# A change to a kernel

A Trainium2 kernel in raw Bass. Each change is traced through the code before it is run; then its result is given, and at the end why.

## The inputs

From the reference program:

~~~python
D_MODEL = 1024
BATCH = 1
SEQ = 512
DEPTH = 2
HEAD_DIM = 64
BLOCK = 128
ROPE_THETA = 10000.0
EPS = 1e-6
FOX_HEADS = 8
DSA_HEADS = 8
IDX_HEADS = 4
IDX_DIM = 64
DSA_TOPK_MAX = 256
RET_HEADS = 8
SWA_Q_HEADS = 8
SWA_KV_HEADS = 2
SWA_WINDOW = 128
N_BRANCH = 4
BRANCH_WIDTH = 8 * HEAD_DIM
D_FF = 2816
CONV_WIDTH = 3
COL_SIZES = (
    FOX_HEADS * HEAD_DIM, FOX_HEADS * HEAD_DIM, FOX_HEADS * HEAD_DIM, FOX_HEADS,
    DSA_HEADS * HEAD_DIM, HEAD_DIM, HEAD_DIM, IDX_HEADS * IDX_DIM, IDX_DIM, IDX_HEADS,
    RET_HEADS * HEAD_DIM, RET_HEADS * HEAD_DIM, RET_HEADS * HEAD_DIM, RET_HEADS * HEAD_DIM,
    SWA_Q_HEADS * HEAD_DIM, SWA_KV_HEADS * HEAD_DIM, SWA_KV_HEADS * HEAD_DIM,
    N_BRANCH * D_MODEL,
)
N_IN = sum(COL_SIZES)
DEPTH_2 = 1
GRID_W = 64
CTX_LEN = 256
MIX_W = D_MODEL
F_GROUPS = 4
F_DIM = D_MODEL // 8
FOURIER_W = F_GROUPS * F_DIM
GDN_HEADS = 4
GDN_DK = D_MODEL // 8
GDN_DV = D_MODEL // 8
QK_W = GDN_HEADS * GDN_DK
V_W = GDN_HEADS * GDN_DV
def setup_inputs(seed=0):
    out = dict(first_inputs(seed))
    for name, value in second_inputs(seed + 1).items():
        if name != "x":
            out[name + "_2"] = value
    return out
def setup_inputs(seed=0):
    import zlib
    import numpy as np
    out = dict(_drawn_inputs(seed))
    spreads = {}
    factors = {'ret_norm': 4.931,
     'attn_sinks': 35.136,
     'conv_b': 4.493,
     'ctx_2': 4.5,
     'c_ctx_2': 8.0,
     'g_gdn_2': 2.889,
     'forget_bias': 34.28,
     'ffn_norm': 3.412}
    for name, (base, spread) in spreads.items():
        noise = np.random.default_rng([zlib.crc32(name.encode()), seed]).standard_normal(out[name].shape)
        drawn = base * np.exp(spread * noise) if base else spread * noise
        out[name] = __import__('jax').numpy.asarray(drawn.astype(out[name].dtype))
    for name, factor in factors.items():
        out[name] = (out[name] * factor).astype(out[name].dtype)
    return out
~~~

## The kernel

This version passes the check below. Parts that the changes do not touch are left out, as marked.

~~~python
from contextlib import ExitStack
import numpy as np
import concourse.bass as bass
from concourse import mybir
F32 = mybir.dt.float32
F32R = mybir.dt.float32r
ALU = mybir.AluOpType
ACT = mybir.ActivationFunctionType
AX_X = mybir.AxisListType.X
P = 128
D_MODEL, SEQ, DEPTH = 1024, 512, 2
KC = D_MODEL // P
TB = SEQ // P
HEAD_DIM, HEADS, IDX_HEADS, N_BRANCH = 64, 8, 4, 4
PAIRS = HEADS // 2
D_FF = 2816
FC = D_FF // P
# ... lines 18 to 33 left out
GH, GD, CHUNK = 4, 128, 64
XB = (SEQ + CTX) // P
# ... lines 36 to 42 left out
MERGE_ITEM = (0, 0, 3, 3)
ADA_ITEM = (1, 2, 4)
SLOTS = 6
HI_SLOTS = 3
FFN_ITEMS = 3 * FC
HIDDEN_OPEN = 2
OPEN = 1
BANKS = 2
PV_LAG, TR_LAG = 3, 2
STEPS = 2 * TB
GATES_FIRST = {"A": 0, "B": 5, "D": 5}
# ... lines 54 to 56 left out
DECAY_ITEM = 6
# ... lines 58 to 72 left out
class Plan:
    def __init__(self):
        self.item_base, self.out_base, self.slot_base, self.bank_base, self.items = {}, {}, {}, {}, {}
        for table in (LAYER, TAIL):
            n = m = 0
            slot, bank = [0] * SLOTS, [0] * BANKS
# ... lines 79 to 91 left out
        self.slack, done = {}, {}
# ... lines 93 to 101 left out
    def item(self, name, layer, turn, j):
        return layer * self.layer_items + turn * self.items[name] + (self.item_base[name] + j)
    def slot_free(self, name, layer, turn, j, later):
        return self.result(name, layer, turn, 0) + (OPEN - self.slack[name, j, later])
    def done(self, name, layer, turn, j):
        return self.result(name, layer, turn, j) + (OPEN + 1)
    def landed(self, name, layer, turn, j):
        s = j % SLOTS
        per = len(range(s, self.items[name], SLOTS))
        return s, (layer * (16 * self.layer_slot[s]) + turn * (16 * per)
                   + 16 * (self.slot_base[name][s] + j // SLOTS + 1))
# ... lines 113 to 119 left out
PLAN = Plan()
# ... lines 121 to 124 left out
    at = 0
# ... lines 126 to 137 left out
CONST_N = sum(CONSTS.values())
def build_program(nc, x_in, stream, small_in, const_in, ctx_in, out):
    with ExitStack() as ctx:
# ... lines 141 to 144 left out
        def sem(name):
            return ctx.enter_context(nc.semaphore(name))
        xT = sb("xT", [P, KC, SEQ])
        hT = sb("hT", [P, KC, SEQ])
        wide = sb("wide", [P, 58, SEQ])
        gates = wide[:, 0:32, :]
        yT = wide[:, 32:48, :]
        ring = sb("ring", [P, SLOTS, KC * P])
        small = sb("small_sb", [P, SMALL_N])
        const = sb("const_sb", [P, CONST_N])
# ... lines 155 to 158 left out
        swapped, swapped_sin = wide[:, 56, :], wide[:, 57, :]
        def same_place(name, at, shape, dtype=F32R):
            return nc.alloc_sbuf_tensor_at(f"{name}_{at}_as_{dtype}", shape, dtype, offset=place[name] + at * SEQ * 4)
        hT_lo = same_place("hT", 0, [P, KC, SEQ])
        ring_lo = same_place("ring", 0, [P, SLOTS, KC * P])
# ... lines 164 to 166 left out
        ring_hi = same_place("wide", 52, [P, HI_SLOTS, KC * P])
# ... lines 168 to 187 left out
        cos, sin, ident, causal, before, tri, barred, upto, chunk_ones, levels = (
            const[:, CONST_AT[k]:CONST_AT[k] + CONSTS[k]] for k in CONSTS)
# ... lines 190 to 211 left out
        def over_rope(n):
# ... lines 213 to 215 left out
            return const[:, at:at + n]
        SC = 2 * XB * GH
        abt = over_rope(XB * 16)
        zz, gg, beta, half_beta, gcum, egc, ed, bs, bg, eqs = (over_rope(SC) for _ in range(10))
# ... lines 220 to 224 left out
        osum, oscale = over_rope(TB * GH), over_rope(TB * GH)
        minus_half = sb("minus_half", [P, 8 * XB])
# ... lines 227 to 229 left out
        dense = psum("dense", [P, BANKS, SEQ])
        scores = psum("scores", [P, 2, SEQ])
        turned = psum("turned", [P, 2, SEQ])
# ... lines 233 to 239 stand in the diff
        evacuated = [sem(f"dense_evacuated{b}") for b in range(BANKS)]
        s_init = sem("init_done")
        squared, square_used, norm_root, norm_inv, h_ready = (
            sem("squared"), sem("square_used"), sem("norm_root"), sem("norm_inv"), sem("h_ready"))
        swap_ready, swap_mul, rope_done = sem("swap_ready"), sem("swap_mul"), sem("rope_done")
        f_dve, f_act, f_bcast, f_copied = (sem("f_dve"), sem("f_act"), sem("f_bcast"), sem("f_copied"))
        dots_ready, relu_ready, score_step, topk_step = (
            sem("dots_ready"), sem("relu_ready"), sem("score_step"), sem("topk_step"))
        scores_ready, logits_ready, negmax_ready, probs_ready, turned_ready, turned_copied, pv_done = (
            sem("scores_ready"), sem("logits_ready"), sem("negmax_ready"), sem("probs_ready"),
            sem("turned_ready"), sem("turned_copied"), sem("pv_done"))
        settled = sem("wait_taken")
        biased = sem("scores_biased")
        y_sum, y_inv, y_norm, y_turned, y_stored = (
            sem("y_sum"), sem("y_inv"), sem("y_norm"), sem("y_turned"), sem("y_stored"))
        st_ready, st_decayed, rv_done, gc_tanh = (
            sem("st_ready"), sem("st_decayed"), sem("rv_done"), sem("gc_tanh"))
        gn_step, gn_pow, yc_norm, yc_turned, yc_stored = (
            sem("gn_step"), sem("gn_pow"), sem("yc_norm"), sem("yc_turned"), sem("yc_stored"))
        merge_add, masks_ready = sem("merge_add"), sem("masks_ready")
        s_io, cond_step, mod_step, h_scaled, x_added = (
            sem("ctx_landed_out_stored"), sem("cond_step"), sem("mod_step"), sem("h_scaled"), sem("x_added"))
        ab_step, ab_act, ab_sums, l2_squared, l2_used, l2_sums, l2_var, l2_ready = (
            sem("ab_step"), sem("ab_act"), sem("ab_sums"), sem("l2_squared"), sem("l2_used"), sem("l2_sums"),
            sem("l2_var"), sem("l2_ready"))
        cq_taps, cq_tanh, cq_done, cq_conv, z_tanh, z_done = (
            sem("cq_taps"), sem("cq_tanh"), sem("cq_done"), sem("cq_conv"), sem("z_tanh"), sem("z_done"))
        v_turned, v_stored, k_turned, k_scaled, kh_turned, kh_stored = (
            sem("v_turned"), sem("v_stored"), sem("k_turned"), sem("k_scaled"), sem("kh_turned"), sem("kh_stored"))
        two = lambda name: (sem(name + "_fwd"), sem(name + "_bwd"))
        u_row, u_diff, u_decay, u_kk, u_a, u_qk, u_x, u_xt, u_attn, u_t0, u_t, u_tt, u_ttc = (
            two(n) for n in ("u_row", "u_diff", "u_decay", "u_kk", "u_a", "u_qk", "u_x", "u_xt", "u_attn", "u_t0",
                             "u_t", "u_tt", "u_ttc"))
        u_as, u_z, u_zc, u_upd, u_lvl, u_kv, u_wu, u_w, u_u = (
# ... lines 274 to 283 stand in the diff
        ATT = ("A", "B", "D")
        ROPES = 4 + 4 + 1 + 4 + 8
        ROPE_BASE = {"pre": 0, "B": 4, "Dkv": 8, "D": 9, "C": 13}
        DOTS = (TB - 1) * IDX_HEADS
        TOPK_ROUNDS = TOPK // 8
        assert 2 * TOPK_ROUNDS == PAIRS * STEPS
        TOPK_STEPS = 2 * TOPK_ROUNDS * (TB - 1) + 2 * (TB - 1) + 1
# ... lines 291 to 312 left out
        def per_head(cols):
            return cols.unsqueeze(2).broadcast_to((cols.shape[0], GH, GD))
# ... lines 315 to 323 left out
        def seen(n, i=-1):
            return 2 * (n - FIRST_L) + i + 1
# ... lines 326 to 331 stand in the diff
            return QK_SCALE if name == "D" else 1.0
        @block.sync
        def _(sp):
            for freed in (dense_done, swap_mul, rope_done, y_stored, yc_stored, yc_norm, up_gate,
                          merge_add, cq_done, z_done, weights_used, *evacuated):
                sp.sem_inc(freed, OPEN)
# ... lines 338 to 340 left out
            sp.dma_start(const[:], const_in).then_inc(s_const, 16)
            def load(name, l, c, later=False):
                for j in range(PLAN.items[name]):
                    s, _ = PLAN.landed(name, l, c, j)
                    at = sp.snap(PLAN.item(name, l, c, j))
                    free = sp.snap(PLAN.slot_free(name, l, c, j, later))
                    if name in ("C", "merge"):
                        decays = sp.snap(l * PAIRS + (c + OPEN if name == "C" else PAIRS + OPEN))
# ... lines 349 to 351 left out
                    sp.wait_ge(dense_done, free)
                    sp.dma_start(ring[:, s:s + 1, :], stream[bass.ds(at, 1)].rearrange("a p n -> p a n")
                                 ).then_inc(landed[s], 16)
# ... lines 355 to 361 left out
            for name, turns, items, _ in TAIL:
                if name == "qkv":
                    sp.wait_ge(dense_done, PLAN.done("down", DEPTH - 1, 1, 3))
# ... lines 365 to 375 left out
        def _(pe):
# ... lines 377 to 383 left out
            def part(name, l, c, j, out_j, k, token_major=False, cols=P):
                s, b = j % SLOTS, out_j % BANKS
                if k == 0:
                    open_bank(name, l, c, out_j)
                    pe.wait_ge(landed[s], PLAN.landed(name, l, c, j)[1])
# ... lines 389 to 396 left out
                if k == KC - 1:
                    last.then_inc(dense_done, 1)
            def product(name, l, c, j, token_major=False, cols=P):
                for k in range(KC):
                    part(name, l, c, j, j, k, token_major, cols)
            def gate_parts(name, l, c, first, done, n):
                for m in range(done, done + n):
                    part(name, l, c, first + m // KC, first + m // KC, m % KC)
            def norm_stats(name, l, number, n=SEQ):
                b = open_bank(name, l, 0, 0)
                for k in range(KC):
# ... lines 408 to 410 left out
                    last.then_inc(square_used if k < KC - 1 else dense_done, 1)
            def three_passes(b, w_lo, w_hi, x_lo, x_hi, first, final):
                nc.tensor.matmul(dense[:, b, :], w_hi, x_hi, start=first, stop=False)
# ... lines 414 to 420 stand in the diff
                        for k in range(KC):
# ... lines 422 to 432 stand in the diff
                            item, m = divmod(j * FC + k, KC)
                            if m == 0:
                                pe.wait_ge(weights_lo, weights_no(name, l, c, item) + 1)
# ... lines 436 to 442 stand in the diff
                        last.then_inc(dense_done, 1)
            def pre(l):
                pe.wait_ge(s_const, 16)
                pe.wait_ge(masks_ready, l + 1)
                for k in range(KC):
                    pe.wait_ge(h_ready, l * (2 * KC) + (k + 1))
                    part("pre", l, 0, 0, 0, k, token_major=True, cols=TOK_COLS)
# ... lines 450 to 452 left out
                for h in range(HEADS):
                    if h >= 2:
                        pe.wait_ge(f_copied, l * HEADS + (h - 1))
                    for j in range(TB):
# ... lines 457 to 461 left out
                pe.wait_ge(rope_done, rope_no("pre", l, 0, 3) + OPEN)
# ... lines 463 to 473 left out
            def attention(name, l, c):
# ... lines 475 to 486 left out
                done = GATES_FIRST[name]
                gate_parts(name, l, c, first_gate, 0, done)
                if name != "A":
                    pe.wait_ge(rope_done, rope_no(name, l, c) + (OPEN + 1))
# ... lines 491 to 542 left out
            def retention(l, c):
# ... lines 544 to 547 left out
                done = 0
# ... lines 549 to 579 left out
            with pe.Fori(0, DEPTH) as l:
# ... lines 581 to 596 left out
                with pe.Fori(0, KC) as d:
                    for n in range(N_BRANCH):
                        b = open_bank("merge", l, d, n)
                        s, count = PLAN.landed("merge", l, d, MERGE_ITEM[n])
# ... lines 601 to 606 left out
                        if n < ADA_T:
                            s, count = PLAN.landed("merge", l, d, ADA_ITEM[n])
# ... lines 609 to 836 left out
            for t in range(TB):
                pe.wait_ge(p_dve, P_MEANS + t + 1)
# ... lines 839 to 845 stand in the diff
            with pe.Fori(0, KC // 2) as c:
                for j in range(2):
                    b = open_bank("out2", L, c, j)
                    pe.wait_ge(landed[j], PLAN.landed("out2", L, c, j)[1])
                    for k in range(KC):
                        last = nc.tensor.matmul(dense[:, b, :], ring[:, j, k * P:(k + 1) * P], yT[:, k, :],
                                                start=(k == 0), stop=(k == KC - 1))
                    last.then_inc(dense_done, 1)
            norm_stats("norm3", L, N_3)
            norm_stats("norm4", L, N_4)
            up("up2", L)
            down("down2", L)
            norm_stats("norm5", L, N_5)
        @block.scalar
        def _(act):
            def result_in(name, l, c, j):
                act.wait_ge(dense_done, PLAN.done(name, l, c, j))
# ... lines 863 to 873 left out
            def swap(name, l, c, j, r):
                b, _ = result_in(name, l, c, j)
                act.wait_ge(swap_mul, r + OPEN)
# ... lines 877 to 880 left out
            def copy(name, l, c, j, dst, scale=1.0, cols=P, blocks=TB):
                b, _ = result_in(name, l, c, j)
# ... lines 883 to 887 left out
                nc.scalar.activation(dst, src, ACT.Copy, scale=scale).then_inc(evacuated[b], 1)
            def gate(name, l, c, j, g):
                at = act.snap(gate_index(name, c) + g)
                b, _ = result_in(name, l, c, j)
# ... lines 892 to 958 left out
            def retention(l, c):
# ... lines 960 to 963 left out
                b, _ = result_in("C", l, c, 3)
# ... lines 965 to 972 left out
            with act.Fori(0, DEPTH) as l:
# ... lines 974 to 986 left out
                with act.Fori(0, FC // 2) as c:
                    for half in range(2):
                        F = act.snap(l * FC + c * 2 + half)
                        act.wait_ge(hidden_ready, F + (HIDDEN_OPEN - 1))
                        for j in range(2):
                            b, _ = result_in("up", l, c, 2 * half + j)
# ... lines 993 to 997 left out
                        _, held = PLAN.bank("up", l, c, 2 * half)
# ... lines 999 to 1009 left out
            with act.Fori(0, 4) as c3:
                for third in range(3):
# ... lines 1012 to 1014 left out
                    for j, (lo, n) in enumerate(((0, SEQ), (SEQ, CTX))):
                        b, _ = result_in("qkv", L, c3, 2 * third + j)
# ... lines 1017 to 1023 left out
                    nc.scalar.activation(tanh, cv[:, bass.ds(c, 1), :], ACT.Tanh, scale=0.5).then_inc(cq_tanh, 1)
            with act.Fori(0, 4) as c:
                b, _ = result_in("uz", L, c, 0)
                settle(act)
                nc.scalar.activation(yT[:, bass.ds(c, 1), :], dense[:, b:b + 1, :], ACT.Copy).then_inc(evacuated[b], 1)
                act.wait_ge(z_done, c + OPEN)
                b, _ = result_in("uz", L, c, 1)
# ... lines 1031 to 1040 left out
            for cc in range(8):
                if cc >= 2:
                    act.wait_ge(l2_used, cc - 1)
                sq = (probs, probsT)[cc % 2][:].rearrange("p a n -> p (a n)")
                nc.scalar.activation(sq[:, 0:XB * P], cv[:, cc, :], ACT.Square).then_inc(l2_squared, 1)
            for r in range(2):
                b, _ = result_in("four", L, 0, r)
                nc.scalar.activation((wc, ws)[r], dense[:, b, :], ACT.Copy, scale=FFT_SCALE).then_inc(evacuated[b], 1)
# ... lines 1049 to 1058 left out
            for t in range(XB):
                act.wait_ge(v_turned, t + 1)
                nc.scalar.activation(vtok[:, t, :], bankB[t % 2], ACT.Copy).then_inc(v_stored, 1)
            for t in range(XB):
                act.wait_ge(kh_turned, t + 1)
                nc.scalar.activation(khT[:, t, :], bankC[t % 2], ACT.Copy).then_inc(kh_stored, 1)
            for n in range(UNITS):
# ... lines 1066 to 1069 left out
                if isl:
                    for d in range(2):
                        act.wait_ge(u_xt[d], n - FIRST_L + 1)
                        nc.scalar.activation(W2["attnT"][d], bankC[d], ACT.Copy).then_inc(u_attn[d], 1)
                for d in range(2):
                    act.wait_ge(u_tt[d], n + 1)
                    nc.scalar.activation(W2["TT"][d], bankB[d], ACT.Copy).then_inc(u_ttc[d], 1)
                for lev in range(1, LEVELS):
                    for d in range(2):
                        act.wait_ge(u_z[d], n * (LEVELS - 1) + lev)
                        nc.scalar.activation(W2["Z"][d], bankB[d], ACT.Copy).then_inc(u_zc[d], 1)
                for d in range(2):
                    act.wait_ge(u_wu[d], n + 1)
                    nc.scalar.activation(W2["wT"][d], bankA[d], ACT.Copy).then_inc(u_w[d], 1)
            for t in range(TB):
                d = int(t < 2)
                act.wait_ge(c_o3[d], 4)
                nc.scalar.activation(SQ4[t], o2[t], ACT.Square).then_inc(p_sq, 1)
            with act.Fori(0, KC // 2) as c:
                for j in range(2):
                    at = act.snap(c * 2 + j)
                    b, _ = result_in("out2", L, c, j)
                    settle(act)
                    nc.scalar.activation(hT[:, bass.ds(at, 1), :], dense[:, b:b + 1, :], ACT.Copy
                                         ).then_inc(evacuated[b], 1)
# ... lines 1095 to 1118 stand in the diff
            with act.Fori(0, 2) as c:
                for j in range(4):
                    at = act.snap(c * 4 + j)
                    b, _ = result_in("down2", L, c, j)
                    settle(act)
                    nc.scalar.activation(hT[:, bass.ds(at, 1), :], dense[:, b:b + 1, :], ACT.Copy, scale=0.5
# ... lines 1125 to 1127 left out
        def _(dve):
            def result_in(name, l, c, j):
                dve.wait_ge(dense_done, PLAN.done(name, l, c, j))
                return PLAN.bank(name, l, c, j)
            def norm(name, l, number, gain, dst, src=xT, n=SEQ, sem=h_ready):
# ... lines 1133 to 1135 left out
                dve.wait_ge(norm_root, number + 1)
                nc.vector.reciprocal(Y[:, 0:n], gC[:, 0:n]).then_inc(norm_inv, 1)
                dve.wait_ge(norm_inv, number + 1)
# ... lines 1139 to 1149 stand in the diff
                        dve.wait_ge(h_ready, ready + (k + 1))
                        nc.vector.tensor_copy(hT_hi[:, k, :], hT[:, k, :]).then_inc(h_hi, 1)
                    if k % 2:
# ... lines 1153 to 1160 stand in the diff
                here = bass.ds(f, 1)
                dve.wait_ge(up_gate, done + OPEN)
                nc.vector.tensor_tensor(hidden[:, here, :], probsT[:, 1:2, :], other[half].rearrange("p (a n) -> p a n", a=1),
                                        ALU.mult).then_inc(hidden_ready, 1)
                dve.wait_ge(hidden_ready, done + HIDDEN_OPEN)
                nc.vector.tensor_copy(hidden_hi[:, here, :], hidden[:, here, :]).then_inc(hidden_hi_ready, 1)
# ... lines 1167 to 1188 stand in the diff
                nc.vector.tensor_tensor(dst, dense[:, b, :], cos, ALU.mult).then_inc(evacuated[b], 1)
                dve.wait_ge(evacuated[b], held + 1)
                dve.wait_ge(swap_mul, r + (OPEN + 1))
                nc.vector.tensor_tensor(dst, dst, swapped_sin[:], ALU.add).then_inc(rope_done, 1)
            def pre(l):
                b, held = PLAN.bank("pre", l, 0, 0)
                dve.wait_ge(evacuated[b], held + 1)
                z = logf[:, 0, :].rearrange("p (t h) -> p t h", t=TB)
                at = dve.snap(l * HEADS + SMALL["forget_bias"])
                bias = small[:, bass.ds(at, HEADS)].unsqueeze(1).broadcast_to((P, TB, HEADS))
# ... lines 1199 to 1204 left out
                nc.vector.scalar_tensor_tensor(out=logf[:, 3, :], in0=logf[:, 0, :], scalar=0.0,
                                               in1=logf[:, 2, :], op0=ALU.min, op1=ALU.subtract).then_inc(f_dve, 1)
# ... lines 1207 to 1234 left out
            def topk_part(l, c, s):
                for i in range(1, TB):
                    work = sel[:, SEL + i, 0:(i + 1) * P]
                    dve.wait_ge(topk_step, l * TOPK_STEPS + c * (STEPS * (TB - 1)) + (TB + s * (TB - 1) + i - (TB - 1)))
# ... lines 1239 to 1244 left out
            def topk_mask(l):
                dve.wait_ge(topk_step, (l + 1) * TOPK_STEPS - (TB - 1))
# ... lines 1247 to 1297 left out
            def retention(l, c):
# ... lines 1299 to 1305 left out
                slot, count = PLAN.landed("C", l, c, DECAY_ITEM)
# ... lines 1307 to 1320 left out
                nc.vector.tensor_tensor(by_head(Y), by_head(O), bcast(mean), ALU.subtract).then_inc(gn_step, 1)
# ... lines 1322 to 1346 left out
            nc.vector.memset(minus_half[:], -0.5).then_inc(s_init, 1)
# ... lines 1348 to 1354 left out
            with dve.Fori(0, DEPTH) as l:
# ... lines 1356 to 1358 left out
                nc.vector.tensor_copy(masks[:], const[:, at:at + 3 * P]).then_inc(masks_ready, 1)
# ... lines 1360 to 1370 left out
                for b in range(BANKS):
                    dve.wait_ge(evacuated[b], held_before("merge", l, b))
                settle(dve)
                with dve.Fori(0, KC) as d:
                    for n in range(N_BRANCH):
                        b, held = result_in("merge", l, d, n)
                        g = dve.snap(d + KC * n)
                        tmp = hT[:, bass.ds(d, 1), :] if n == 0 else (Y if n % 2 else gC)[:].rearrange("p (a n) -> p a n", a=1)
                        nc.vector.scalar_tensor_tensor(out=tmp, in0=gates[:, bass.ds(g, 1), :], scalar=1.0,
# ... lines 1380 to 1382 left out
                        if n:
                            dve.wait_ge(merge_add, l * (3 * KC) + d * 3 + (n - 1 + OPEN))
                            nc.vector.tensor_tensor(hT[:, bass.ds(d, 1), :], hT[:, bass.ds(d, 1), :], tmp, ALU.add
                                                    ).then_inc(merge_add, 1)
                bias = small[:, bass.ds(l * ADA_L + SMALL["b_ada"], ADA_L)].unsqueeze(2).broadcast_to((P, ADA_L, 2))
                nc.vector.tensor_tensor(mod[:, bass.ds(l * (2 * ADA_L), 2 * ADA_L)].rearrange("p (s w) -> p s w", w=2),
                                        Yt[:, 0:2 * ADA_L].rearrange("p (s w) -> p s w", w=2), bias, ALU.add
                                        ).then_inc(mod_step, 1)
                with dve.Fori(0, KC // 2) as c:
                    for j in range(2):
                        b, held = result_in("out", l, c, j)
# ... lines 1394 to 1401 stand in the diff
                with dve.Fori(0, FC // 2) as c:
                    for half in range(2):
# ... lines 1404 to 1410 stand in the diff
                                u = (side_a, side_b)[j][half][:, shift:SEQ]
                                nc.vector.scalar_tensor_tensor(out=u, in0=dense[:, b, 0:SEQ - shift],
                                                               scalar=small[:, bass.ds(at + tap, 1)], in1=u,
                                                               op0=ALU.mult, op1=ALU.add).then_inc(done, 1)
# ... lines 1415 to 1423 left out
                def add_down(c, j):
                    b, held = result_in("down", l, c, j)
# ... lines 1426 to 1432 stand in the diff
            m4 = mod[:].rearrange("p (s k w) -> p s k w", s=6, w=2)
            dve.wait_ge(mod_step, DEPTH)
# ... lines 1435 to 1451 left out
            norm("normX", L, N_X, lambda k: gain[:, 1, k:k + 1], hctx, src=xc, n=CTX, sem=h_scaled)
            shifted(N_X, hctx, 0, 1, CTX, 0)
            norm("normL", L, N_L, lambda k: gain[:, 0, k:k + 1], hx, sem=h_scaled)
# ... lines 1455 to 1484 left out
            dve.wait_ge(evacuated[0], PLAN.bank("ab", L, 0, 0)[1] + 1)
# ... lines 1486 to 1502 left out
            dve.wait_ge(l2_sums, 1)
# ... lines 1504 to 1527 left out
            for n in range(UNITS):
# ... lines 1529 to 1559 left out
                for d, b in both:
                    dve.wait_ge(u_t0[d], n + 1)
                    nc.vector.tensor_tensor(heads(W2["T"][d]), ident.unsqueeze(1).broadcast_to((P, GH, P)),
                                            heads(W2["A_level"][d]), ALU.subtract).then_inc(u_t[d], 1)
                for lev in range(1, LEVELS):
                    for d, b in both:
# ... lines 1566 to 1568 left out
                        nc.vector.tensor_tensor(W2["TT"][d], W2["TT"][d], bankC[d], ALU.subtract).then_inc(u_lvl[d], 1)
# ... lines 1570 to 1595 left out
                                                    ).then_inc(c_o2[d], 1)
            for t in range(TB):
                dve.wait_ge(p_sq, t + 1)
# ... lines 1599 to 1615 stand in the diff
            norm("norm4", L, N_4, lambda k: gain[:, 3, k:k + 1], hT, sem=h_scaled)
            shifted(N_4, hT, 3, 0, SEQ, 2 * KC)
# ... lines 1618 to 1621 left out
            with dve.Fori(0, FC // 2) as c:
                for half in range(2):
                    f = dve.snap(c * 2 + half)
                    b, held = result_in("up2", L, c, 2 * half + 1)
                    at = dve.snap(f * 9 + SMALL["dwc"])
                    dve.wait_ge(taps, f + (2 * DEPTH * FC + 1))
                    dve.wait_ge(evacuated[b], held + 1)
                    for m, (dy, dx) in enumerate(others):
                        r0, r1, c0, c1 = max(0, -dy), rows8 - max(0, dy), max(0, -dx), GRID_W - max(0, dx)
                        u = grid(side_b[half])[:, r0:r1, c0:c1]
                        v = grid(grid_in[half])[:, r0 + dy:r1 + dy, c0 + dx:c1 + dx]
                        if m:
                            dve.wait_ge(conv_step, f * 8 + (2 * DEPTH * FC + m))
                        nc.vector.scalar_tensor_tensor(out=u, in0=v,
                                                       scalar=small[:, bass.ds(at + (3 * (dy + 1) + dx + 1), 1)],
                                                       in1=u, op0=ALU.mult, op1=ALU.add
                                                       ).then_inc(conv_step, 1)
                    dve.wait_ge(up_tanh, f + (DEPTH * FC + 1))
                    nc.vector.scalar_tensor_tensor(out=probsT[:, 1, :], in0=probsT[:, 0, :], scalar=1.0,
# ... lines 1641 to 1648 stand in the diff
        def _(pool):
            def swap_sin(r):
# ... lines 1651 to 1678 stand in the diff
                with pool.Fori(0, ROPES - 2 * PAIRS) as r:
                    swap_sin(l * ROPES + r)
                with pool.Fori(0, PAIRS) as c:
                    R = pool.snap(l * PAIRS + c)
# ... lines 1683 to 1685 left out
                    nc.gpsimd.tensor_tensor(inv_std[:], var[:], halves[:], ALU.pow).then_inc(gn_pow, 1)
                ffn("up", l)
            pool.wait_ge(l2_var, 1)
            nc.gpsimd.tensor_tensor(l2s[:], l2v[:], minus_half[:], ALU.pow).then_inc(l2_ready, 1)
            pool.wait_ge(kh_stored, XB)
            for n in range(UNITS):
# ... lines 1692 to 1710 left out
                if n >= 4:
# ... lines 1712 to 1715 left out
                            pool.wait_ge(c_o2[1 - d], seen(7 - n, 1))
                            nc.gpsimd.tensor_tensor(o2[b][hs, :], o2[b][hs, :], W2["oscan"][d][hs, :], ALU.add
                                                    ).then_inc(c_o3[d], 1)
# ... lines 1719 to 1725 stand in the diff
def _columns():
    sizes = dict(qA=512, kA=512, vA=512, fA=8, qB=512, kB=64, vB=64, qI=256, kI=64, wI=4, qC=512, kC=512,
                 vC=512, gC=512, qD=512, kD=128, vD=128, gates=4096)
    return dict(zip(sizes, np.cumsum([0] + list(sizes.values()))[:-1].tolist()))
AT = _columns()
def _layer_items(a, l):
# ... lines 1732 to 1759 left out
    down = np.concatenate([_blocks(a["w_down"][l][:, d * P:(d + 1) * P]) for d in range(KC)], 1)
# ... lines 1761 to 1769 left out
def _tail_items(a):
# ... lines 1771 to 1781 left out
    at = np.arange(SEQ)
# ... lines 1783 to 1789 left out
    down = np.concatenate([_blocks(w_down[:, d * P:(d + 1) * P]) for d in range(KC)], 1)
# ... lines 1791 to 1802 left out
    half = HEAD_DIM // 2
# ... lines 1804 to 1852 left out
~~~

## The check

Each version is built for the chip and then run in the instruction-level simulator with its race detector on. The run must end, and the outputs must be finite and agree with the reference within bounds. A version can fail by a data race, a semaphore race, a deadlock, NaN or inf, wrong values, a read of memory that it has not written, or a refusal by the build. The simulator fills memory that was never written with NaN and refuses most reads of bytes that still belong to an earlier tile.

## Change 1, to the kernel above

~~~diff
--- before.py
+++ after.py
@@ -233,7 +233,7 @@
         O = psum("O", [P, SEQ])
         Yt = psum("Yt", [P, SEQ])
         side_a, side_b = (probs[:, 0, :], Y[:]), (probs[:, 1, :], gC[:])
-        grid_in = (swapped, swapped_sin)
+        grid_in = (const[:, 0:SEQ], const[:, SEQ:2 * SEQ])
         s_x, s_small, s_const = sem("x_landed"), sem("small_landed"), sem("const_landed")
         landed = [sem(f"item_landed{s}") for s in range(SLOTS)]
         dense_done = sem("dense_done")
@@ -274,10 +274,11 @@
             two(n) for n in ("u_as", "u_z", "u_zc", "u_upd", "u_lvl", "u_kv", "u_wu", "u_w", "u_u"))
         c_ws, c_v, c_sd, c_s, c_oi, c_o1, c_o2, c_o3 = (
             two(n) for n in ("c_ws", "c_v", "c_sd", "c_s", "c_oi", "c_o1", "c_o2", "c_o3"))
-        p_sq, p_dve, p_pow, p_turned = (sem(n) for n in ("p_sq", "p_dve", "p_pow", "p_turned"))
+        p_sq, p_dve = (sem(n) for n in ("p_sq", "p_dve"))
         P_SUMS, P_MEANS, P_SCALED, P_GATED = TB, TB + 1, 2 * TB + 1, 3 * TB + 1
-        weights_hi, weights_lo, weights_used, hidden_hi_ready, hidden_lo_ready, h_hi, h_lo_even, h_lo_odd = (
-            sem(n) for n in ("weights_hi", "weights_lo", "weights_used", "hidden_hi_ready", "hidden_lo_ready",
+        hi_landed = [sem(f"hi_landed{s}") for s in range(HI_SLOTS)]
+        weights_lo, weights_used, hidden_hi_ready, hidden_lo_ready, h_hi, h_lo_even, h_lo_odd = (
+            sem(n) for n in ("weights_lo", "weights_used", "hidden_hi_ready", "hidden_lo_ready",
                              "h_hi", "h_lo_even", "h_lo_odd"))
         taps, conv_step, up_tanh, up_gate, hidden_ready = (
             sem("taps"), sem("conv_step"), sem("up_tanh"), sem("up_gate"), sem("hidden_ready"))
@@ -326,6 +327,8 @@
         block = ctx.enter_context(nc.Block())
         def weights_no(name, l, c, j):
             return l * FFN_ITEMS + (c * 4 + j if name.startswith("up") else c * (FC // 2) + (j + 2 * FC))
+        def hi_slot(name, c, j):
+            return weights_no(name, 0, c, j) % HI_SLOTS
         def settle(eng):
             eng.sem_inc(settled, 1)
         def softmax_scores(name):
@@ -414,7 +417,7 @@
                 nc.tensor.matmul(dense[:, b, :], w_hi, x_lo, start=False, stop=False)
                 return nc.tensor.matmul(dense[:, b, :], w_lo, x_hi, start=False, stop=final)
             def up(name, l):
-                with pe.Fori(0, FC // 2) as c:
+                for c in range(FC // 2):
                     for j in range(4):
                         b = open_bank(name, l, c, j)
                         pe.wait_ge(weights_lo, weights_no(name, l, c, j) + 1)
@@ -422,11 +425,11 @@
                             cols = slice(k * P, (k + 1) * P)
                             if j == 0:
                                 pe.wait_ge(h_lo_odd if k % 2 else h_lo_even, l * (KC // 2) + (k // 2 + 1))
-                            last = three_passes(b, ring_lo[:, j, cols], ring_hi[:, j % 2, cols], hT_lo[:, k, :],
+                            last = three_passes(b, ring_lo[:, j, cols], ring_hi[:, hi_slot(name, c, j), cols], hT_lo[:, k, :],
                                                 hT_hi[:, k, :], k == 0, k == KC - 1)
                         last.then_inc(dense_done, 1)
             def down(name, l):
-                with pe.Fori(0, 2) as c:
+                for c in range(2):
                     for j in range(4):
                         b = open_bank(name, l, c, j)
                         for k in range(FC):
@@ -436,7 +439,7 @@
                             if j == 0 and k in (0, FC - 2, FC - 1):
                                 pe.wait_ge(hidden_lo_ready, l * FC + max(k + 1, FC - 2))
                             cols = slice(m * P, (m + 1) * P)
-                            last = three_passes(b, ring_lo[:, item % SLOTS, cols], ring_hi[:, item % HI_SLOTS, cols],
+                            last = three_passes(b, ring_lo[:, item % SLOTS, cols], ring_hi[:, hi_slot(name, c, item), cols],
                                                 hidden_lo[:, k, :], hidden_hi[:, k, :], k == 0, k == FC - 1)
                             if m == KC - 1 and item < FC // 2 - 1:
                                 last.then_inc(weights_used, 1)
@@ -839,7 +842,7 @@
                 for h in range(GH):
                     last = nc.tensor.transpose((bankA + bankB)[t][:, h * P:(h + 1) * P], o2[t][:, h * P:(h + 1) * P],
                                                ident)
-                last.then_inc(p_turned, 1)
+                last.then_inc(l2_sums, 1)
             pe.wait_ge(p_dve, P_GATED)
             evac_wait("four", L, 0, 13)
             settle(pe)
@@ -1095,24 +1098,18 @@
             norm("norm3", L, N_3, hT)
             act.wait_ge(x_added, KC)
             norm("norm4", L, N_4)
-            def up_split(c, j):
-                slot, count = PLAN.landed("up2", L, c + j // 2, (j + 2) % 4)
-                act.wait_ge(landed[slot], count)
-                nc.scalar.activation(ring_hi[:, j % 2, :], ring[:, slot, :], ACT.Copy).then_inc(weights_hi, 1)
             with act.Fori(0, FC // 2) as c:
                 for half in range(2):
                     f = act.snap(c * 2 + half)
                     act.wait_ge(hidden_ready, f + (DEPTH * FC + HIDDEN_OPEN - 1))
                     b, _ = result_in("up2", L, c, 2 * half)
                     nc.scalar.activation(side_a[half], dense[:, b, :], ACT.Copy).then_inc(evacuated[b], 1)
-                    up_split(c, 2 * half)
                     at = act.snap(f * 9 + SMALL["dwc"])
                     b, held = result_in("up2", L, c, 2 * half + 1)
                     settle(act)
                     nc.scalar.activation(side_b[half], dense[:, b, :], ACT.Identity,
                                          scale=small[:, bass.ds(at + 4, 1)]).then_inc(taps, 1)
                     nc.scalar.activation(grid_in[half], dense[:, b, :], ACT.Copy).then_inc(evacuated[b], 1)
-                    up_split(c, 2 * half + 1)
                     act.wait_ge(conv_step, f * 8 + (2 * DEPTH * FC + 8))
                     act.wait_ge(up_gate, f + (DEPTH * FC + OPEN))
                     nc.scalar.activation(probsT[:, 0, :], side_b[half], ACT.Tanh, scale=0.5).then_inc(up_tanh, 1)
@@ -1139,11 +1136,6 @@
                 for k in range(KC):
                     nc.vector.scalar_tensor_tensor(out=dst[:, k, 0:n], in0=src[:, k, 0:n], scalar=gain(k),
                                                    in1=Y[:, 0:n], op0=ALU.mult, op1=ALU.mult).then_inc(sem, 1)
-            def split_weights(name, l, c, j):
-                slot, count = PLAN.landed(name, l, c, j)
-                hi = j % (2 if name.startswith("up") else HI_SLOTS)
-                dve.wait_ge(landed[slot], count)
-                nc.vector.tensor_copy(ring_hi[:, hi, :], ring[:, slot, :]).then_inc(weights_hi, 1)
             def split_h(l, ready):
                 for k in range(KC + 1):
                     if k < KC:
@@ -1153,8 +1145,6 @@
                         dve.wait_ge(h_hi, l * KC + k)
                         nc.vector.tensor_tensor(hT_lo[:, k - 1, :], hT[:, k - 1, :], hT_hi[:, k - 1, :],
                                                 ALU.subtract).then_inc(h_lo_even, 1)
-            def up_split(name, l, c, j):
-                split_weights(name, l, c + j // 2, (j + 2) % 4)
             def store_hidden(l, c, half, other):
                 f = dve.snap(c * 2 + half)
                 done = dve.snap(l * FC + c * 2 + (half + 1))
@@ -1167,22 +1157,6 @@
                 dve.wait_ge(hidden_hi_ready, done)
                 nc.vector.tensor_tensor(hidden_lo[:, here, :], hidden[:, here, :], hidden_hi[:, here, :], ALU.subtract
                                         ).then_inc(hidden_lo_ready, 1)
-            def down_steps(name, l, evacuate):
-                used = l * (2 * (FC // 2 - 1)) + OPEN
-                for c in range(2):
-                    steps = [(KC * (j - 3) + KC - 1, 0, c, j) for j in range(2, FC // 2)]
-                    if c == 0:
-                        steps += [(KC * (j + 8) + KC - 1, 0, 1, j) for j in range(2)]
-                    steps += [(FC * (j + 1) - 1, 1, c, j) for j in range(4)]
-                    for _, is_result, cc, j in sorted(steps):
-                        if is_result:
-                            evacuate(cc, j)
-                            continue
-                        if cc == 1 and j == 1:
-                            dve.wait_ge(dense_done, PLAN.done(name, l, 0, 3))
-                        elif cc or j > 2:
-                            dve.wait_ge(weights_used, used + (cc * (FC // 2 - 1) + j - (2 if j > 2 else j // 2)))
-                        split_weights(name, l, cc, j)
             def rope(name, l, c, j, r, dst):
                 b, held = result_in(name, l, c, j)
                 dve.wait_ge(swap_ready, r + 1)
@@ -1394,8 +1368,6 @@
                         x = xT[:, bass.ds(c * 2 + j, 1), :]
                         nc.vector.scalar_tensor_tensor(out=x, in0=dense[:, b:b + 1, :], scalar=0.5, in1=x,
                                                        op0=ALU.mult, op1=ALU.add).then_inc(evacuated[b], 1)
-                for j in range(2):
-                    split_weights("up", l, 0, j)
                 norm("norm2", l, 2 * l + 1, lambda k: small[:, bass.ds(l * KC + (SMALL["ffn_norm"] + k), 1)], hT)
                 split_h(l, l * (2 * KC) + KC)
                 settle(dve)
@@ -1404,7 +1376,6 @@
                         F = dve.snap(l * FC + c * 2 + half)
                         for j in range(2):
                             b, held = result_in("up", l, c, 2 * half + j)
-                            up_split("up", l, c, 2 * half + j)
                             at = dve.snap((l * (2 * FC) + c * 2 + (half + j * FC)) * 4 + SMALL["conv"])
                             dve.wait_ge(taps, F * 2 + (j + 1))
                             for shift, tap, done in ((1, 1, conv_step), (2, 0, evacuated[b])):
@@ -1426,7 +1397,9 @@
                     x = xT[:, c * 4 + j, :]
                     nc.vector.scalar_tensor_tensor(out=x, in0=dense[:, b, :], scalar=0.5, in1=x,
                                                    op0=ALU.mult, op1=ALU.add).then_inc(evacuated[b], 1)
-                down_steps("down", l, add_down)
+                for c in range(2):
+                    for j in range(4):
+                        add_down(c, j)
             norm("normf", DEPTH, N_F, lambda k: small[:, SMALL["final_norm"] + k:SMALL["final_norm"] + k + 1], xT)
             L = DEPTH
             sm = lambda name, at=0, n=1: small[:, SMALL[name] + at:SMALL[name] + at + n]
@@ -1599,17 +1572,15 @@
                 nc.vector.tensor_reduce(osum[:, t * GH:(t + 1) * GH], heads(SQ4[t]), AX_X, ALU.add).then_inc(p_dve, 1)
             dve.wait_ge(p_dve, P_SUMS)
             nc.vector.tensor_scalar(osum[:], osum[:], 1.0 / GD, EPS, ALU.mult, ALU.add).then_inc(p_dve, 1)
-            dve.wait_ge(p_pow, 1)
+            dve.wait_ge(l2_ready, 2)
             for t in range(TB):
                 nc.vector.tensor_tensor(heads(o2[t]), heads(o2[t]), per_head(oscale[:, t * GH:(t + 1) * GH]), ALU.mult
                                         ).then_inc(p_dve, 1)
             for t in range(TB):
-                dve.wait_ge(p_turned, t + 1)
+                dve.wait_ge(l2_sums, t + 2)
                 z = zT[:, :, t * P:(t + 1) * P]
                 nc.vector.scalar_tensor_tensor(out=z, in0=heads((bankA + bankB)[t]), scalar=half_gdn[:, 0:1], in1=z,
                                                op0=ALU.mult, op1=ALU.mult).then_inc(p_dve, 1)
-            for j in range(2):
-                split_weights("up2", L, 0, j)
             norm("norm3", L, N_3, lambda k: gain[:, 2, k:k + 1], hT, src=hT)
             residual(N_3)
             dve.wait_ge(x_added, KC)
@@ -1641,8 +1612,6 @@
                                                    in1=side_b[half], op0=ALU.add, op1=ALU.mult).then_inc(up_gate, 1)
                     dve.wait_ge(evacuated[0], PLAN.bank("up2", L, c, 2 * half)[1] + 1)
                     store_hidden(L, c, half, side_a)
-            dve.wait_ge(weights_hi, weights_no("down2", L, 0, 2))
-            down_steps("down2", L, lambda c, j: None)
             norm("norm5", L, N_5, lambda k: gain[:, 4, k:k + 1], hT, src=hT)
             residual(N_5)
         @block.gpsimd
@@ -1651,28 +1620,48 @@
                 pool.wait_ge(swap_ready, r + 1)
                 pool.wait_ge(rope_done, r + OPEN)
                 nc.gpsimd.tensor_tensor(swapped_sin[:], swapped[:], sin, ALU.mult).then_inc(swap_mul, 1)
-            def low_weights(name, l, c, j):
-                hi = j % (2 if name.startswith("up") else HI_SLOTS)
-                slot = j % SLOTS
-                pool.wait_ge(weights_hi, weights_no(name, l, c, j) + 1)
-                nc.gpsimd.tensor_tensor(ring_lo[:, slot, :], ring[:, slot, :], ring_hi[:, hi, :], ALU.subtract
+            def item_at(w):
+                return ("", w // 4, w % 4) if w < 2 * FC else ("down", *divmod(w - 2 * FC, FC // 2))
+            def consumed(name, l, w):
+                kind, c, j = item_at(w)
+                down = name.replace("up", "down")
+                if kind == "":
+                    pool.wait_ge(dense_done, PLAN.done(name, l, c, j))
+                elif j == FC // 2 - 1:
+                    pool.wait_ge(dense_done, PLAN.done(down, l, c, 3))
+                else:
+                    pool.wait_ge(weights_used, l * (2 * (FC // 2 - 1)) + (OPEN + c * (FC // 2 - 1) + j + 1))
+            def high_weights(name, l, w):
+                kind, c, j = item_at(w)
+                at = pool.snap(PLAN.item(kind and name.replace("up", "down") or name, l, c, j))
+                if w >= HI_SLOTS:
+                    consumed(name, l, w - HI_SLOTS)
+                nc.gpsimd.dma_start(ring_hi[:, w % HI_SLOTS:w % HI_SLOTS + 1, :],
+                                    stream[bass.ds(at, 1)].rearrange("a p n -> p a n")
+                                    ).then_inc(hi_landed[w % HI_SLOTS], 16)
+            def low_weights(name, l, w):
+                kind, c, j = item_at(w)
+                slot, count = PLAN.landed(kind and name.replace("up", "down") or name, l, c, j)
+                pool.wait_ge(landed[slot], count)
+                pool.wait_ge(hi_landed[w % HI_SLOTS], l * (16 * FFN_ITEMS // HI_SLOTS) + 16 * (w // HI_SLOTS + 1))
+                nc.gpsimd.tensor_tensor(ring_lo[:, slot, :], ring[:, slot, :], ring_hi[:, w % HI_SLOTS, :], ALU.subtract
                                         ).then_inc(weights_lo, 1)
             def ffn(name, l):
-                for j in range(2):
-                    low_weights(name, l, 0, j)
+                pool.wait_ge(dense_done, PLAN.done("merge", l, KC - 1, N_BRANCH - 1) if name == "up"
+                             else PLAN.done("out2", l, 0, 0))
+                for w in range(HI_SLOTS):
+                    high_weights(name, l, w)
+                for w in range(2):
+                    low_weights(name, l, w)
                 for k in range(1, KC, 2):
                     pool.wait_ge(h_hi, l * KC + (k + 1))
                     nc.gpsimd.tensor_tensor(hT_lo[:, k, :], hT[:, k, :], hT_hi[:, k, :], ALU.subtract
                                             ).then_inc(h_lo_odd, 1)
                 settle(pool)
-                with pool.Fori(0, FC // 2) as c:
-                    for half in range(2):
-                        for j in range(2 * half, 2 * half + 2):
-                            low_weights(name, l, c + j // 2, (j + 2) % 4)
-                down = name.replace("up", "down")
-                for c in range(2):
-                    for j in range(0 if c else 2, FC // 2):
-                        low_weights(down, l, c, j)
+                for w in range(2, FFN_ITEMS):
+                    if w + 1 < FFN_ITEMS:
+                        high_weights(name, l, w + 1) if w + 1 >= HI_SLOTS else None
+                    low_weights(name, l, w)
             pool.wait_ge(s_const, 16)
             pool.wait_ge(s_init, INITS)
             with pool.Fori(0, DEPTH) as l:
@@ -1719,7 +1708,7 @@
                     for d in range(2):
                         pool.wait_ge(c_o3[d], 2 * (n - 4) + 2)
             pool.wait_ge(p_dve, P_MEANS)
-            nc.gpsimd.tensor_tensor(oscale[:], osum[:], minus_half[:, 0:TB * GH], ALU.pow).then_inc(p_pow, 1)
+            nc.gpsimd.tensor_tensor(oscale[:], osum[:], minus_half[:, 0:TB * GH], ALU.pow).then_inc(l2_ready, 1)
             ffn("up2", DEPTH)
 def _blocks(w, cols=P):
     return w.reshape(-1, P, P).transpose(1, 0, 2).reshape(P, -1)
~~~

### Trace

1. Hunks in order:
- `grid_in` moves from wide 56 and 57 to const columns 0:512 and 512:1024.
- `p_pow`, `p_turned` and `weights_hi` go; three `hi_landed` semaphores come.
- `hi_slot` is `weights_no % 3`.
- PE `up` and `down` become Python loops and read `ring_hi` by `hi_slot`.
- PE's o2 transposes increment `l2_sums`.
- ACT and DVE lose `up_split`, `split_weights` and `down_steps`; DVE calls `add_down` directly.
- DVE waits on `l2_ready` 2 and `l2_sums` t+2.
- Pool gains `item_at`, `consumed`, `high_weights` (DMA from `stream` to `ring_hi`) and a `low_weights` that waits for both landings.
- Pool's second pow increments `l2_ready`.

2. Geometry. `ring_hi` starts at wide 52 and has 3*1024 columns, so its slots are wide 52-53, 54-55 and 56-57. The third slot covers `swapped` and `swapped_sin`. `up` formerly used two slots and now uses three, which explains the `grid_in` move. No byte is added to SBUF. Semaphores: three removed, three added, net zero.

3. Item numbering. FC is 22 and `FFN_ITEMS` is 66. `item_at(0)` gives ("",0,0), w=43 gives ("",10,3), w=44 gives ("down",0,0), w=54 gives ("down",0,10), w=65 gives ("down",1,10). `weights_no("down",0,1,10)` is 11+10+44=65, the same. PE's slots: up c=1, j=0 is w=4, slot 1; down item 0 is 44%3=2. Since 66%3=0, the layer term does not shift the slot. The expression `kind and name.replace(...) or name` picks "up" for an empty kind, "down" otherwise, and "down2" in the tail.

4. Landing counts. `hi_landed[s]` waits for l*(16*66//3)=352l plus 16*(w//3+1). At l=0, w=0 that is 16; w=65 gives 352; l=1, w=0 gives 368. At l=2, w=65 it is 1056. Could two DMAs in flight share one semaphore, the hazard the Trainium skill's DMA page describes? DMA w+3 waits for consumption of w, which needs `weights_lo` from `low_weights(w)`, which waited for the full landing of w. Only one is in flight per slot.

5. Overwrites. For an up item `consumed` waits `dense_done` at the item's own result, and every read of that item precedes it. For down, PE increments `weights_used` at m==7 for items 0..9, ten per half. Pool waits 20l + OPEN + 10c + j + 1: l=0, c=0, j=0 gives 2, the opening increment plus one; c=1, j=9 gives 21. Item 10 waits for down result 3, where its last chunk 87 is read. The increments sit on matmuls, which complete in program order by the TensorE page. The slot is free each time.

6. Does pool's order lock? It issues high 0..2, low 0 and 1, the odd h_lo blocks, then for w=2 high 3 (waits result 0) and low 2. Result 0 needs only low 0 and the h_lo blocks, all already issued. At w=20, high 21 waits item 18, whose low is done. At w=43, high 44 waits item 41, up c=10, j=1, with low 41 done. At w=54, high 55 waits down item 8 (w=52), needing lows to 52. At w=64, high 65 waits w=62; at w=65 nothing more is fetched. No wait points forward.

7. Ring landings with this order. Up slot j is refilled when its old result is done, which needs no later pool work. Down item 6 needs slot 0, last read within result 0, whose items are 0, 1 and 2. Turn 1's item 0 replaces item 6, read in result 2. `low_weights` waits `landed[slot]` directly, replacing DVE's and ACT's waits. In-place ring writes finish before PE reads through `weights_lo`, and the next load follows `dense_done`.

8. The removed block held `weights_hi` waits and DVE's pacing in down. All printed uses of `weights_hi` are removed. DVE evacuates c=0, j=0..3, then c=1, in PE's order; `result_in` supplies each wait. In the tail ACT evacuates down2, so DVE has nothing there until norm5, which waits for its root. PE's `weights_lo` thresholds are unchanged.

9. The first high DMA in a layer now starts after the last merge product, before out. Is wide 52-57 still live? Merge reads gates in 0-31 and yT in 32-47, and writes hT, Y and gC. `swapped_sin` was read by rope's final add, which raises `rope_done`; PE waits on rope in attention and in retention, and so before merge. Q/K/V consumers precede merge on PE too. After down, the next layer's swap waits on a later PE result. The printed code closes this apart from unseen aliases.

10. Tail start: pool waits out2 result (0,0). PE got there after `p_dve, P_GATED` and the four evacuation wait, and out2 reads yT only. GDN work buffers possibly over wide 52-57 have finished by then. The placements themselves are left out.

11. Moved `grid_in`. The name tuple starts `cos, sin`, unpacked in CONSTS order, and rope multiplies [P,SEQ] by `cos`, so 0:1024 is cos and sin. ident, tri and the rest lie beyond. Rope ends before the tail. `over_rope` values (abt, gcum, osum, oscale) live there: GDN is finished and `oscale` was read before the gate step. What is read after up2? `gain[:, 4, k]` in norm5. If `gain` were an `over_rope` buffer, the grid copy would destroy it; lines 220 to 224 and 1435 to 1451 are left out, so that stays open. ACT writes all 512 columns before conv reads; reuse two f later is held by `hidden_ready`.

12. Merged semaphores. `l2_ready`: pool's L2 pow gives 1, the output pow gives 2, both on pool, the second after `p_dve`. DVE waits 2. `l2_sums`: DVE first waits 1; one `l2_var` and one pow over `minus_half`, 8*6 columns, fit a single sums increment. The transposes give 2..5 against t+2 for t=0..3. PE is the only incrementer printed; its first increment is in left-out lines.

13. Legality. `ring` loads from `stream` on SP without a cast, so the source is float32; `ring_hi` is float32r. The DMA page says a float32r destination always casts and casting is allowed only from GpSimd. This DMA is issued there. Destination [P,1,1024] matches the rearranged source; 128 rows of 4 KiB are few descriptors. Pool's subtraction touches SBUF only. If the cast rounds as the copy did, hi+lo is the former split.

14. Forecast: no printed fault is found. The riskiest new access is the DMA into slot 2 over `swapped`, closed by pool's wait on the last merge result and by `consumed`. Residual risks are `gain` lying over the rope columns, which would give wrong values, and an unseen alias in wide 56-57. A pass is expected.

Verdict before the run: it passes the check (chance of passing: 72 in 100).

### Result

The version passed the check. It also gave the right result on a Trainium2 chip.

## Why change 1 passed

A near version failed with a data race:

~~~text
RaceCondition: Single-core race (core 0)
WRITE(wide) without proper synchronization with prior op READ(wide_52_as_dt.float32r_55) which is Pool instruction #469, but this WRITE is only synchronized with Pool instructions through #467.
Prior Instruction I-14428 :  PL TensorTensor wait:S[hi_landed2]>=720 out=[dt.float32r@ring_0_as_dt.float32r_50_set+2048:[[6144, 128], [1, 1024]]] in=[dt.float32@ring_set+2048:[[6144, 128], [1, 1024]], dt.float32r@wide_52_as_dt.float32r_55_set+2048:[[3072, 128], [1, 1024]]] op=AluOpType.subtract  update:S[weights_lo]++1
[cut]
~~~

From that version to this one:

~~~diff
--- before.py
+++ after.py
@@ -234,5 +234,5 @@
         Yt = psum("Yt", [P, SEQ])
         side_a, side_b = (probs[:, 0, :], Y[:]), (probs[:, 1, :], gC[:])
-        grid_in = (swapped, swapped_sin)
+        grid_in = (const[:, 0:SEQ], const[:, SEQ:2 * SEQ])
         s_x, s_small, s_const = sem("x_landed"), sem("small_landed"), sem("const_landed")
         landed = [sem(f"item_landed{s}") for s in range(SLOTS)]
~~~

The easiest place to break was slot 2 of `ring_hi`. `same_place("wide", 52, [P, HI_SLOTS, KC * P])` gives three slots of two SEQ columns each, so slot 2 is wide 56 and 57, the bytes of `swapped` and `swapped_sin`. The change makes `up2` use all three slots through `w % HI_SLOTS`. The old `j % 2` kept the passing kernel's up weights in slots 0 and 1.

The near version kept `grid_in = (swapped, swapped_sin)`. Its message names a Pool subtract reading the `ring_hi` alias at +2048, slot 2, after `hi_landed2` >= 720. That count is 2*352 + 16, so it is w=2 in the tail.

The unnamed later WRITE(wide) is ACT's first `grid_in[half]` copy: only the `grid_in` line differs between the two versions, and the next such copy waits for up2 result 3, which needs Pool's later subtracts. The first copy waits for up2 result 1, for which PE needs from Pool only `weights_lo` through item 1 and the odd `hT_lo` blocks. Nothing on that path orders it after Pool's subtract for w=2.

`grid_in = (const[:, 0:SEQ], const[:, SEQ:2 * SEQ])` removes the shared bytes; rope's last use of `cos` and `sin` lies before the tail. The deciding rule, that a write must be ordered after an earlier read of the same bytes, comes from the message; the overlap comes from the code.

The trace in hindsight. Step 2 decided it: it places slot 2 on wide 56-57 and says this "explains the `grid_in` move". It did not follow the old `grid_in` into the w=2 read, and step 14 ranked the merge-side wait as the main closure instead. The counts 368, 1056, 2 and 21 recompute.

The result settles step 11's doubt for this run: if `gain` lay over the rope columns, norm5 would have used damaged values. It also settles step 13's question whether the casting DMA's high part works, in simulator and on chip. Steps 9 to 12 rested partly on left-out placements, CONSTS widths and first increments.

To carry over. When a ring starts using one more slot of a buffer that others alias, list every name on that slot's bytes and check each later write against the reads of the new slot, including in the last phase of the kernel.
